# A change to a kernel

A Trainium2 kernel in Tile. Each change is traced through the code before it is run; then its result is given, and at the end why.

## The inputs

From the reference program:

~~~python
D_MODEL = 1024
BATCH = 1
SEQ = 1024
DEPTH = 1
PLE_DIM = 256
D_FF = 2816
EPS = 1e-6
GLA_HEADS = 4
GLA_DK = 128
GLA_DV = 256
GLA_LOWRANK = 16
GLA_TAU = 16.0
GLA_CHUNK = 64
DSA_HEADS = 8
DSA_LATENT = 128
IDX_HEADS = 8
IDX_DIM = 64
TOPK_MAX = 256
Q_BLOCK = 128
REL_BUCKETS = 32
REL_MAX_DIST = 128
IN_SIZES = (
    GLA_HEADS * GLA_DK,
    GLA_HEADS * GLA_DK,
    GLA_HEADS * GLA_DV,
    GLA_HEADS * GLA_DV,
    GLA_LOWRANK,
    DSA_HEADS * DSA_LATENT,
    DSA_LATENT,
    IDX_HEADS * IDX_DIM,
    IDX_DIM,
    IDX_HEADS,
    2 * D_MODEL,
)
D_IN = sum(IN_SIZES)
kernel_name = "gla_dsa_parallel_hybrid_macaron"
_drawn_inputs = setup_inputs
def setup_inputs(seed: int = 0) -> dict:
    key = jax.random.key(seed)
    ks = jax.random.split(key, 24)
    L, D, F = DEPTH, D_MODEL, D_FF
    def dense(k, shape, fan_in):
        return jax.random.normal(k, shape, jnp.float32) * (fan_in ** -0.5)
    def gain(k, shape):
        return 1.0 + 0.05 * jax.random.normal(k, shape, jnp.float32)
    return {
        "x": jax.random.normal(ks[0], (BATCH, SEQ, D), jnp.float32),
        "p": jax.random.normal(ks[1], (DEPTH, BATCH, SEQ, PLE_DIM), jnp.float32),
        "ffn1_norm": gain(ks[2], (L, D)),
        "ffn1_w_in": dense(ks[3], (L, D, 2 * F), D),
        "ffn1_w_out": dense(ks[4], (L, F, D), F),
        "mix_norm": gain(ks[5], (L, D)),
        "mix_w_in": dense(ks[6], (L, D, D_IN), D),
        "gla_alpha_w": dense(ks[7], (L, GLA_LOWRANK, GLA_HEADS * GLA_DK), GLA_LOWRANK),
        "gla_alpha_b": 0.1 * jax.random.normal(ks[8], (L, GLA_HEADS * GLA_DK), jnp.float32),
        "gla_out_norm": gain(ks[9], (L, GLA_HEADS * GLA_DV)),
        "gla_w_out": dense(ks[10], (L, GLA_HEADS * GLA_DV, D), GLA_HEADS * GLA_DV),
        "ckv_norm": gain(ks[11], (L, DSA_LATENT)),
        "dsa_w_out": dense(ks[12], (L, DSA_HEADS * DSA_LATENT, D), DSA_HEADS * DSA_LATENT),
        "rel_bias": 0.5 * jax.random.normal(ks[13], (REL_BUCKETS, DSA_HEADS), jnp.float32),
        "mix_w_out": dense(ks[14], (L, D, D), D),
        "ffn2_norm": gain(ks[15], (L, D)),
        "ffn2_w_in": dense(ks[16], (L, D, 2 * F), D),
        "ffn2_w_out": dense(ks[17], (L, F, D), F),
        "ple_norm": gain(ks[18], (L, D)),
        "ple_w_gate": dense(ks[19], (L, D, D), D),
        "ple_w_proj": dense(ks[20], (L, PLE_DIM, D), PLE_DIM),
        "final_norm": gain(ks[21], (D,)),
    }
def setup_inputs(seed=0):
    import zlib
    import numpy as np
    out = dict(_drawn_inputs(seed))
    spreads = {}
    factors = {'gla_alpha_b': 4.714,
     'gla_out_norm': 11.206,
     'ckv_norm': 8.0,
     'ffn2_norm': 3.299,
     'ple_norm': 55.328}
    for name, (base, spread) in spreads.items():
        noise = np.random.default_rng([zlib.crc32(name.encode()), seed]).standard_normal(out[name].shape)
        drawn = base * np.exp(spread * noise) if base else spread * noise
        out[name] = __import__('jax').numpy.asarray(drawn.astype(out[name].dtype))
    for name, factor in factors.items():
        out[name] = (out[name] * factor).astype(out[name].dtype)
    return out
~~~

## The kernel

This version passes the check below. Parts that the changes do not touch are left out, as marked.

~~~python
import math
from contextlib import ExitStack
import numpy as np
import concourse.bass as bass
import concourse.tile as tile
from concourse import mybir
F32 = mybir.dt.float32
FR = mybir.dt.float32r
U8 = mybir.dt.uint8
I32 = mybir.dt.int32
AF = mybir.ActivationFunctionType
ALU = mybir.AluOpType
AX = mybir.AxisListType
NOSYNC = mybir.DependencyInfo(mybir.DependencyClass.NoSync, mybir.DependencyReason.DATA)
PSUM = bass.MemoryType.PSUM
DRAM = bass.MemoryType.DRAM
P = 128
T = 1024
KD = 8
NF = 22
KP = KD // 2
FP = NF // 2
ROLE = (0, 2, 1, 3)
SETS = [(ROLE[r], list(range(r))) for r in (1, 2, 3)]
SETS += [(ROLE[k % 4], list(range(k, k + 4))) for k in range(FP - 4)]
SETS += [(ROLE[k % 4], list(range(k, FP))) for k in (FP - 3, FP - 1, FP - 2, FP - 4)]
EARLY = 3
TURN = [(i + 3) % FP for i in range(FP)]
PLAIN = 3
EPS = 1e-6
TOPK_PACE = 8.4
FILL_EARLY = 0
AFTER = 3
H = 4
LEVELS = (1, 2, 4, 8, 16, 32, 64)
AH = 8
SCALE = 128.0 ** -0.5
LOW31 = 2 ** 31 - 1
TINY = 2.0 ** -126
SIGNED = 6
TOPK_ROUND = 5.0
FUTURE = -2.0e38
NEG = -1.0e30
SEVEN = (1, 6, 7, 5, 4, 2, 3)
BLOCK = {1: 0, 2: 1, 4: 2, 5: 3, 6: 4, 7: 5, 3: 6}
G1, GM, G2, GP, GF, GO = (8 * i for i in range(6))
GAB, GCK, NG = 48, 52, 53
MISC, IQ, DKV, GQ, GK, GV, DQ, GR, GT = 0, 1, 5, 6, 10, 14, 22, 30, 38
def F(ap):
    return ap.bitcast(F32)
class Layer:
    def __init__(self, tc, a):
        self.tc, self.nc, self.a = tc, tc.nc, a
        self.pe = None
        self.te, self.ve, self.ac, self.pl = (_InOrder(tc, getattr(tc.nc, e)) for e in ("tensor", "vector", "scalar", "gpsimd"))
    def pool(self, name, bufs=1, side=None, space=None):
        kw = {}
        if space is not None:
            kw["space"] = space
        if space is not DRAM:
            kw["reuse_waits"] = "tile"
        if side is not None:
            kw["side"] = side
        cm = self.tc.tile_pool(name=name, bufs=bufs, **kw)
        return cm
    def unit(self, pool, tag, name, dtype=F32, bufs=None, shape=(P, T)):
        kw = {} if bufs is None else {"bufs": bufs}
        return pool.tile(list(shape), dtype, tag=tag, name=name, **kw)
    def banks(self, **tags):
        if self.pe is not None:
            self.pe.close()
        self.pe = ExitStack()
        self.pp = self.pe.enter_context(self.pool("ps" + "".join(tags), space=PSUM))
        self.tags = tags
        self.turn = {"d": 0, "s": 0}
    def psum(self, shape, dtype, tag=None, name=None):
        if tag in self.tags:
            return self.pp.tile(shape, dtype, tag=tag, name=name, bufs=self.tags[tag])
        more = {"d": "e", "s": "t"}[tag]
        own = {"d": 2, "s": 1}[tag]
        n = own + self.tags.get(more, 0)
        i = self.turn[tag]
        self.turn[tag] = (i + 1) % n
        if i < own:
            return self.pg.tile(shape, dtype, tag=tag, name=name, bufs=own)
        return self.pp.tile(shape, dtype, tag=more, name=name, bufs=self.tags[more])
    def weight(self, src, kt, small=None, ac=None, eng=None):
        nc = self.nc
        def tile_(tag, dtype):
            if small is not None:
                return small.tile([P, kt * P], dtype, tag="m", name=tag)
            return self.wp.tile([P, kt * P], dtype, tag=tag, name=tag, bufs=2)
# ... lines 93 to 95 left out
        wl = tile_("wl", FR)
        (ac or nc.scalar).activation(wh, raw, AF.Copy)
        (eng or self.weng).tensor_tensor(wl, raw, F(wh), op=ALU.subtract)
        return wh, wl
    def dense(self, src, kt, xs, w=None, halves=(0, 1), te=None, mid=None):
        te = te or self.nc.tensor
        wh, wl = w or self.weight(src, kt)
        ps = {h: self.psum([P, 512], F32, tag="d", name="pd") for h in halves}
        for k in range(kt):
            xh, xl = xs[k]
            ks = slice(k * P, (k + 1) * P)
            for w, moving in ((wh, (xh, xl)), (wl, (xh,))):
                for h in halves:
                    hs = slice(h * 512, h * 512 + 512)
                    for x in moving:
                        te.matmul(ps[h], w[:, ks], x[:, hs],
                                         start=(k == 0 and w is wh and x is xh),
                                         stop=(k == kt - 1 and w is wl))
            if mid is not None and k == kt - 3:
                next(mid, None)
        return [(slice(h * 512, h * 512 + 512), ps[h]) for h in halves]
    def split(self, src, pool, tag, gain=None, ac=None, eng=None):
        ac, eng = ac or self.nc.scalar, eng or self.nc.vector
        xh = pool.tile([P, T], FR, tag=tag, name="xh")
        xl = pool.tile([P, T], FR, tag=tag, name="xl")
        if gain is None:
            ac.activation(xh, src, AF.Copy)
            eng.tensor_tensor(xl, src, F(xh), op=ALU.subtract)
        else:
            g = self.gains[:, gain:gain + 1]
            ac.activation(xh, src, AF.Copy, scale=g)
            eng.scalar_tensor_tensor(xl, src, g, F(xh), op0=ALU.mult, op1=ALU.subtract)
        return xh, xl
    def rfactor(self, ss, n, out, direct=True, c0=0, c1=8):
        for _ in self.rsteps(ss, n, out, self.nc.tensor, direct, c0, c1):
            pass
    def rsteps(self, ss, n, out, te, direct=True, c0=0, c1=8):
        nc = self.nc
        nb = c1 - c0
        r = self.rp.tile([P, 8], F32, tag="r8", name="r8", bufs=2)[:, :nb]
        for a in range(c0, c1, 4):
            pt = self.psum([P, 4, P], F32, tag="s", name="pstat")
            for c in range(4):
                te.transpose(pt[:, c, :], ss[:, (a + c) * P:(a + c + 1) * P], self.ident)
            nc.vector.tensor_reduce(r[:, a - c0:a - c0 + 4], pt, axis=AX.X, op=ALU.add)
        nc.vector.tensor_scalar(r, r, 1.0 / n, EPS, op0=ALU.mult, op1=ALU.add)
        nc.gpsimd.tensor_tensor(r, r, self.mhalf[:, :nb], op=ALU.pow)
        if direct:
            dg = ss[:, c0 * P:c1 * P]
            nc.vector.tensor_tensor(dg.rearrange("p (c t) -> p c t", c=nb),
                                    self.ident[:, None, :].broadcast_to([P, nb, P]),
                                    r[:, :, None].broadcast_to([P, nb, P]), op=ALU.mult)
            yield
            for a in range(0, nb * P, 512):
                ps = self.psum([P, 512], F32, tag="s", name="pr")
                te.matmul(ps, self.ones, dg[:, a:a + 512], start=True, stop=True)
                nc.scalar.activation(out[:, c0 * P + a:c0 * P + a + 512], ps, AF.Copy)
            return
        pt = self.psum([P, 512], F32, tag="s", name="pr")
        te.transpose(pt[:nb, :P], r, self.ident)
        rt = self.rp.tile([P, P], F32, tag="rt", name="rt", bufs=1)
        nc.vector.tensor_copy(rt[:nb, :], pt[:nb, :P])
        row = self.dr.tile([nb, P], F32, name="d_r")
# ... lines 159 to 161 left out
    def sums7(self, src, plain):
        nc = self.nc
        raw = self.wp.tile([P, 8, P], F32, tag="wr", name="wr", bufs=2)
        nc.sync.dma_start(raw[:, :4, :].rearrange("p a b -> p (a b)"), src)
        if not plain:
            a21, a11, a12, a22, s1, s2, s3, s4 = (raw[:, i, :] for i in range(8))
            add, sub = ALU.add, ALU.subtract
            for o, x, y, op in ((s1, a21, a22, add), (s2, s1, a11, sub), (s3, a11, a21, sub), (s4, a12, s2, sub)):
                self.pl.tensor_tensor(o, x, y, op=op)
        return raw, slice(0, 4) if plain else slice(1, 8)
    def split7(self, raw, use):
        nc = self.nc
        n = use.stop - use.start
        wh = self.wp.tile([P, n, P], FR, tag="wh", name="wh", bufs=2)
        wl = self.wp.tile([P, n, P], FR, tag="wl", name="wl", bufs=2)
        self.ac.activation(wh, raw[:, use, :], AF.Copy)
        self.ve.tensor_tensor(wl, raw[:, use, :], F(wh), op=ALU.subtract)
        return wh, wl
    def seven(self, w, xs, ps, first, last):
        wh, wl = w
        for p in SEVEN:
            i, x = BLOCK[p], xs[p]
            for ww, half in ((wh, 0), (wh, 1), (wl, 0)):
                self.te.matmul(ps[p], ww[:, i, :], x[:, half * 512:half * 512 + 512],
                                      start=first and ww is wh and half == 0, stop=last and ww is wl)
    def begin(self, steps):
        raws = [self.sums7(*steps[i]) for i in range(2)]
        ready = [self.split7(*r) for r in raws]
        return [self.sums7(*steps[2])], ready
    def part(self, src, pool, tag, eng, ac=None):
        o = pool.tile([P, T], FR, tag=tag, name="xo")
        (ac or self.ac).activation(o[:, :512], src, AF.Copy)
        eng.tensor_tensor(o[:, 512:], src, F(o[:, :512]), op=ALU.subtract)
        return o
    def diffs(self, pool, b1, b2, *eng):
        lo, hi = slice(0, 512), slice(512, 1024)
        t1, t2, t3, t4 = (pool.tile([P, 512], F32, tag="m", name="m") for _ in range(4))
        for e, o, x, y in zip(eng, (t1, t3, t2, t4), (b1[:, hi], b2[:, hi], b2[:, hi], b2[:, lo]),
                              (b1[:, lo], b1[:, hi], t1, t2)):
            e.tensor_tensor(o, x, y, op=ALU.subtract)
        return t1, t2, t3, t4
    def load(self, pool, src, *tiles):
        b = []
        for j in tiles:
            t = pool.tile([P, T], F32, tag="t", name="b")
            self.nc.sync.dma_start(t, src[j])
            b.append(t)
        return b
    def combine(self, ps, pool):
        m1, u2, u3 = (pool.tile([P, 512], F32, tag="m", name="m") for _ in range(3))
        self.ac.activation(m1, ps[1], AF.Copy)
        self.ve.tensor_tensor(u2, m1, ps[6], op=ALU.add)
        self.ve.tensor_tensor(u3, u2, ps[7], op=ALU.add)
        return m1, u2, u3
    def outputs(self, ps, pool, g, u):
        lo, hi = slice(0, 512), slice(512, 1024)
        m1, u2, u3 = self.combine(ps, pool)
        for o, x, p in ((u[:, hi], u3, 5), (g[:, hi], u2, 5), (u[:, lo], u3, 4), (g[:, lo], m1, 2),
                        (g[:, hi], g[:, hi], 3)):
            self.ve.tensor_tensor(o, x, ps[p], op=ALU.add)
    def ffn(self, hs, xs, R, w_in, w_out, gain, gain2, d, pool, xa, follow):
        nc = self.nc
        hid = d["hid"]
        R, rs = R
# ... lines 226 to 229 left out
        self.first, follow = [], list(follow)
        xin, ops, made = {}, {}, []
        def ahead():
            ready.append(self.split7(*raws.pop(0)))
            if steps[self.at:]:
                raws.append(self.sums7(*steps[self.at]))
                self.at += 1
        def m():
            return pool.tile([P, 512], F32, tag="m", name="m")
        def sums(b1, b2, eng):
            return self.diffs(pool, b1, b2, self.ve, self.pl, eng, self.pl)
        def load(src, *tiles):
            return self.load(pool, src, *tiles)
        def early(kp):
            b = []
            for j in (2 * kp, 2 * kp + 1):
                t = pool.tile([P, T], F32, tag="t", name="xs")
                self.ve.scalar_tensor_tensor(t, hs[j], self.gains[:, gain + j:gain + j + 1], R,
                                               op0=ALU.mult, op1=ALU.mult)
                nc.sync.dma_start(d["xn"][j], t)
                b.append(t)
            t1, t2, t3, t4 = sums(*b, self.pl)
            nc.sync.dma_start(d["t4"][kp], t4)
            yield
            xin[kp] = {p: self.part(t, pool, "xb", self.ve) for p, t in ((6, t2), (7, t3), (5, t1))}
        def late(kp):
            b1, b2 = load(d["xn"], 2 * kp, 2 * kp + 1)
            t4 = m()
            nc.sync.dma_start(t4, d["t4"][kp])
            for p, t in ((1, b1[:, lo]), (4, t4), (2, b2[:, lo]), (3, b2[:, hi])):
                xin[kp][p] = self.part(t, xa, "x", self.pl if p > 3 else self.ve)
        def parts(i, *todo):
            for p, t in todo:
                ops.setdefault(i, {})[p] = self.part(t, *((xa, "x") if p < 5 else (pool, "xb")), self.ve)
# ... lines 264 to 288 left out
        def banks(keys):
            return {p: self.psum([P, 512], F32, tag="d", name="pd") for p in keys}
        for f in range(NF):
            for kp in range(KP):
# ... lines 293 to 314 left out
                if kp == KP - 1:
                    g = pool.tile([P, T], F32, tag="t", name="g")
                    u = pool.tile([P, T], F32, tag="t", name="u")
# ... lines 318 to 374 left out
    def norm(self, hs, xs_pool, gain, tpool, ordered):
        nc = self.nc
        ve, ac, pl = (self.ve, self.ac, self.pl) if ordered else (nc.vector, nc.scalar, nc.gpsimd)
        xs = []
        parts = [self.unit(self.rp, "ss", "ss", bufs=1), self.unit(tpool, "t", "ss")]
        R = self.unit(self.rp, "R", "R", bufs=1)
        def take(j):
            xs.append(self.split(hs[j], xs_pool, "x", gain + j, ac, ve))
            ss = parts[j % 2]
            if j < 2:
                ac.activation(ss, hs[j], AF.Square)
            else:
                sq = self.unit(tpool, "t", "sq")
                ac.activation(sq, hs[j], AF.Square)
                (ve if j % 2 or j > 3 else pl).tensor_tensor(ss, ss, sq, op=ALU.add)
            if j == KD - 1:
                ve.tensor_tensor(parts[0], parts[0], parts[1], op=ALU.add)
        return xs, take, R, self.rsteps(parts[0], T, R, self.te)
    def run(self):
# ... lines 394 to 401 left out
        for nm, n in (("h", 8), ("q", 4), ("k", 4), ("v", 8), ("sgr", 8), ("dq", 8), ("gate", 16),
                      ("og", 8), ("od", 8), ("hid", NF), ("xn", KD)):
            d[nm] = [dr.tile([P, T], F32, name=f"d_{nm}{i}") for i in range(n)]
        d["t4"] = [dr.tile([P, 512], F32, name=f"d_t4{i}") for i in range(KP)]
        d["ts"] = [dr.tile([P, T], F32, name=f"d_ts{i}") for i in range(2 * EARLY)]
        d["dkv"] = dr.tile([P, T], F32, name="d_dkv")
        d["bias"] = dr.tile([P, AH, 256], F32, name="d_bias")
        d["rel"] = dr.tile([AH, 384], F32, name="d_rel")
# ... lines 410 to 416 left out
        self.gains = cp.tile([P, NG], F32, name="gains")
        nc.sync.dma_start(self.gains, a["gains"])
        self.first, self.at = self.begin([(a["w1i"][0, kp], True) for kp in range(3)]), 3
        hs = []
        for j in range(KD):
            hj = self.unit(fp, f"h{j}", f"h{j}")
            nc.sync.dma_start(hj, a["xT"][j])
            hs.append(hj)
        self.ident = cp.tile([P, P], F32, name="ident")
        nc.sync.dma_start(self.ident, a["consts"][:, 0:128])
        self.ones = cp.tile([P, P], F32, name="ones")
        nc.vector.memset(self.ones, 1.0)
        self.mhalf = cp.tile([P, 8], F32, name="mhalf")
        nc.vector.memset(self.mhalf, -0.5)
        xs, take, R, rs = self.norm(hs, xp, G1, fp, False)
        for j in range(KD):
            take(j)
        xs, R, rs = self.ffn(hs, xs, (R, rs), a["w1i"], a["w1o"], G1, GM, d, fp, xp, (a["wm"][MISC], a["wm"][IQ]))
        for j in range(KD):
            nc.sync.dma_start(d["h"][j], hs[j])
        ef.close()
        self.banks(e=2, t=3)
        ek = ExitStack()
        mk = ek.enter_context(self.pool("mk"))
        em = ExitStack()
        mv = em.enter_context(self.pool("mv", side="right"))
        self.mixer_in(xs, (R, rs), d, mk, mv)
        self.banks(qk=3, pv=1, t=1)
        ea = ExitStack()
        at = ea.enter_context(self.pool("at"))
        gates = [(GT + i, d["gate"][i], AF.Sigmoid) for i in range(16)]
        self.weave(self.latent(d, mk, at), self.project(gates[:16 - AFTER], xs, R, mv, te=self.te),
                   16 - AFTER, 36 * AH // 2, FILL_EARLY)
        ea.close()
        ek.close()
        ey = ExitStack()
        yp = ey.enter_context(self.pool("y", bufs=16))
        hp = ey.enter_context(self.pool("h2"))
        og, first = self.linear_parts(d, yp, hp)
        self.te.last = self.mark
        for _ in self.project(gates[16 - AFTER:], xs, R, mv, te=self.te):
            pass
        em.close()
        ex.close()
        self.banks(e=5)
        self.weng = nc.vector
        ef = ExitStack()
        fp = _Tagged(ef.enter_context(self.pool("f2")), {"xb": 12, "t": 4, "m": 7})
        hs, xs, R, rs = self.mixer_out(d, og, first, yp, hp, fp)
        xs, R, rs = self.ffn(hs, xs, (R, rs), a["w2i"], a["w2o"], G2, GP, d, fp, yp, (a["wpg"][0], a["wpg"][1]))
        pxs = []
        for j in range(2):
            pj = self.unit(fp, "t", "pj")
            nc.sync.dma_start(pj, a["pT"][j])
            pxs.append(self.split(pj, fp, "xb"))
        ss = self.unit(fp, "xb", "ss")
        Rf = self.unit(fp, "xb", "Rf")
        for half in range(2):
            cs = slice(half * 512, half * 512 + 512)
            def pair(n, **kw):
                (_, pg), = self.dense(a["wpg"][n], KD, xs, halves=(half,), **kw)
                (_, pp), = self.dense(None, 2, pxs, w=self.weight(a["wpp"][n], 2, fp), halves=(half,))
                return pp, pg
            done = []
            if half == 0:
                done = [pair(0, te=self.te, w=self.first.pop(0))]
                next(rs)
                done.append(pair(1, te=self.te, w=self.first.pop(0), mid=rs))
            for n in range(KD):
                pp, pg = done.pop(0) if done else pair(n)
                t = self.unit(fp, "t", "t1")
                g, y = t[:, :512], t[:, 512:]
# ... lines 489 to 498 left out
            self.rfactor(ss, T, Rf, c0=4 * half, c1=4 * half + 4)
            for n in range(KD):
                h = hs[n][:, cs]
                nc.vector.scalar_tensor_tensor(h, h, self.gains[:, GF + n:GF + n + 1], Rf[:, cs],
                                               op0=ALU.mult, op1=ALU.mult)
                nc.sync.dma_start(a["out"][n][:, cs], h)
        ef.close()
        ey.close()
        ew.close()
        self.pe.close()
        es.close()
    def weave(self, first, second, n, price, early):
        done, marks, self.mark = 0.0, [], None
        for got in first:
            done += got
            while len(marks) < n and done >= price * len(marks) / n - early:
                marks.append(self.mark)
        for mark in marks:
            self.te.last = mark
            next(second)
    def mixer_in(self, xs, R, d, mk, mv):
        nc, a = self.nc, self.a
        wm = a["wm"]
        R, rs = R
        cm = mk.tile([P, P], F32, name="cm")
        nc.sync.dma_start(cm, a["consts"][:, 256:384])
        self.m1 = mk.tile([P, 256], F32, name="m1")
        nc.sync.dma_start(self.m1, a["consts"][:, 384:640])
        eg = ExitStack()
        mi = eg.enter_context(self.pool("mi"))
        ei = ExitStack()
        mx = ei.enter_context(self.pool("mx"))
        def proj(i, **kw):
            return self.dense(wm[i], KD, xs, **kw)
        first = [proj(MISC, te=self.te, w=self.first.pop(0))]
        next(rs)
        first.append(proj(IQ, te=self.te, w=self.first.pop(0), mid=rs))
        self.weng = nc.gpsimd
        self.misc = misc = mi.tile([P, T], F32, name="misc")
        for hs, pm in first[0]:
            nc.vector.tensor_tensor(misc[:, hs], pm, R[:, hs], op=ALU.mult)
        zero = mv.tile([P, T], F32, tag="ev", name="zero", bufs=2)
        nc.vector.memset(zero, 0.0)
        kst = mx.tile([P, T], FR, name="kst")
        kz0 = mx.tile([P, T], FR, name="kz0")
        kz1 = mx.tile([P, T], FR, name="kz1")
        klo = mx.tile([P, T], FR, tag="rl", name="klo", bufs=2)
        lo, hi = slice(0, 64), slice(64, 128)
        nc.scalar.activation(kst[lo], misc[lo], AF.Copy)
        nc.scalar.activation(kz0[lo], misc[lo], AF.Copy)
        nc.scalar.activation(kz0[hi], zero[hi], AF.Copy)
        nc.scalar.activation(kz1[lo], zero[lo], AF.Copy)
        nc.vector.tensor_tensor(klo[lo], misc[lo], F(kst[lo]), op=ALU.subtract)
        nc.sync.dma_start(F(kst[hi]), F(klo[lo]))
        nc.sync.dma_start(F(kz1[hi]), F(kz0[lo]))
        iw = mx.tile([P, 8, 8], F32, name="iw")
        sc = [None, None] + [mk.tile([P, (b + 1) * P], F32, name=f"sc{b}") for b in range(2, 8)]
        self.sc = sc
        def index_query(n):
            q = mv.tile([P, T], F32, tag="ev", name="iq", bufs=2)
            for hs, pq in proj(IQ + n) if n else first[1]:
                nc.vector.tensor_tensor(q[:, hs], pq, R[:, hs], op=ALU.mult)
            qh = [mx.tile([P, T], FR, tag="qh", name="qh", bufs=4) for _ in range(2)]
            ql = mx.tile([P, T], FR, tag="ql", name="ql", bufs=2)
            nc.scalar.activation(qh[0][lo], q[lo], AF.Copy)
            nc.scalar.activation(qh[1][hi], q[hi], AF.Copy)
            nc.vector.tensor_tensor(ql[lo], q[lo], F(qh[0][lo]), op=ALU.subtract)
            nc.vector.tensor_tensor(ql[hi], q[hi], F(qh[1][hi]), op=ALU.subtract)
            nc.sync.dma_start(F(qh[0][hi]), F(qh[0][lo]))
            nc.sync.dma_start(F(qh[1][lo]), F(qh[1][hi]))
            return qh, ql
        def index_score(n, qh, ql):
            for b in range(2, 8):
                nk = (b + 1) * P
                bs = slice(b * P, (b + 1) * P)
                for i in range(2):
                    h = 2 * n + i
                    cols = [(c, min(c + 512, nk)) for c in range(0, nk, 512)]
                    if b == 4:
                        cols = [(0, 384), (384, 640)]
                    pss = [self.psum([P, 512], F32, tag="s", name="psc") for _ in cols]
                    for (c0, c1), ps in zip(cols, pss):
                        nc.tensor.matmul(ps[:, :c1 - c0], qh[i][:, bs], kst[:, c0:c1], start=True, stop=False)
                    for (c0, c1), ps in zip(cols, pss):
                        nc.tensor.matmul(ps[:, :c1 - c0], ql[:, bs], (kz0, kz1)[i][:, c0:c1], start=False, stop=True)
                    r = mx.tile([P, T], F32, tag="rl", name="relu", bufs=2)
                    for (c0, c1), ps in zip(cols, pss):
                        nc.scalar.activation(r[:, c0:c1], ps[:, :c1 - c0], AF.Relu)
                    w = iw[:, b, h:h + 1]
                    if h == 0:
                        nc.vector.tensor_scalar(sc[b], r[:, :nk], w, None, op0=ALU.mult)
                    else:
                        nc.vector.scalar_tensor_tensor(sc[b], r[:, :nk], w, sc[b], op0=ALU.mult, op1=ALU.add)
        iq = [index_query(0)]
        for g in range(2):
            pt = self.psum([P, 4, P], F32, tag="s", name="ptr")
            for c in range(4):
                b = g * 4 + c
                nc.tensor.transpose(pt[:, c, :], misc[:, b * P:(b + 1) * P], self.ident)
            nc.vector.tensor_scalar(iw[:, g * 4:g * 4 + 4, :], pt[:, :, 96:104], 8.0 ** -0.5, 64.0 ** -0.5,
                                    op0=ALU.mult, op1=ALU.mult)
        for n in range(1, 4):
            iq.append(index_query(n))
            index_score(n - 1, *iq[n - 1])
        dkv = mv.tile([P, T], F32, tag="ev", name="dkv", bufs=2)
# ... lines 604 to 607 left out
        ei.close()
        rounds = self.topk(sc, cm, mv)
        todo = []
        for h in range(H):
# ... lines 612 to 617 left out
        spent = 0.0
        for t, _ in enumerate(self.project(todo, xs, R, mv)):
            while spent < TOPK_PACE * (t + 1):
                got = next(rounds, None)
                if got is None:
                    break
                spent += got
            if t < 24 and t % 6 == 5:
                while next(gla):
                    pass
        for _ in rounds:
            pass
        eg.close()
    def topk(self, sc, cm, mv):
# ... lines 632 to 634 left out
        def small(name, dtype=F32):
            return mv.tile([P, 6], dtype, name=f"k_{name}")
# ... lines 637 to 639 left out
        junk = [mv.tile([P, T], U8, name=f"k_junk{i}") for i in range(2)]
# ... lines 641 to 661 left out
        def update(bit, signed):
            c = slice(SIGNED - 2, 6) if signed else slice(0, SIGNED - 2)
            ve.tensor_tensor(t[:, c], s[:, c], thr[:, c], op=ALU.is_ge)
            ve.tensor_scalar(inc[:, c], t[:, c], -2.0 ** 31 if bit == 31 else 2.0 ** bit, None, op0=ALU.mult)
            ve.tensor_tensor(key[:, c], key[:, c], inc[:, c], op=ALU.bitwise_or)
            if bit == 31:
                ve.tensor_scalar(flip[:, c], key[:, c], 31, None, op0=ALU.arith_shift_right)
                ve.tensor_scalar(flip[:, c], flip[:, c], LOW31, None, op0=ALU.bitwise_xor)
                ve.tensor_scalar(flip[:, c], flip[:, c], LOW31 if signed else -2 ** 31, None,
                                 op0=ALU.bitwise_and if signed else ALU.bitwise_or)
# ... lines 672 to 707 left out
        for b in bl:
            n, c = (b + 1) * P, slice(b - 2, b - 1)
            le = junk[:, :n]
            eq, cum = (mv.tile([P, T], F32, tag="ev", name=nm, bufs=2)[:, :n] for nm in ("eq", "cum"))
# ... lines 712 to 719 left out
    def project(self, todo, xs, R, mv, te=None):
        nc = self.nc
        for w, dst, kind in todo:
            z = mv.tile([P, T], F32, tag="ev", name="z", bufs=2)
            for hs, pz in self.dense(self.a["wm"][w], KD, xs, te=te):
                nc.scalar.activation(z[:, hs], pz, AF.Copy, scale=SCALE if kind == "q" else 1.0)
            nc.gpsimd.tensor_tensor(z, z, R, op=ALU.mult)
            if kind is not None and kind != "q":
                nc.scalar.activation(z, z, kind)
            nc.sync.dma_start(dst, z)
            yield 10.4
    def gla(self, d, gp):
        nc, a = self.nc, self.a
        c8 = "p (c t) -> p c t"
        lm = gp.tile([P, len(LEVELS), 64], U8, name="lm")
        lf = gp.tile([P, len(LEVELS) * 64], F32, tag="A", name="lf", bufs=1)
        nc.sync.dma_start(lf, a["consts"][:, 1024:])
        nc.vector.tensor_copy(lm, lf.rearrange("p (l t) -> p l t", t=64))
        aw = gp.tile([P, H * P], F32, name="aw")
        nc.sync.dma_start(aw, a["alpha_w"])
        BUFS = {"e": 3, "X": 2, "o": 2}
        def u(tag, shape=(P, T), dtype=F32):
            return gp.tile(list(shape), dtype, tag=tag, name=f"g_{tag}", bufs=BUFS.get(tag, 1))
        def quarters(n=P):
            for g in range(2):
                yield slice(g * 4, g * 4 + 4), self.psum([P, 4, n], F32, tag="s", name="pq"), range(4 * g, 4 * g + 4)
        for h in range(H):
# ... lines 747 to 764 left out
            V = u("V", shape=(P, 8, 256))
# ... lines 766 to 773 left out
            A = u("A", shape=(P, 8, P))
# ... lines 775 to 780 left out
            for li, m in enumerate(LEVELS):
                nn = T // (2 * m)
                v3 = lambda t: t.rearrange("p (n j) -> p n j", j=2 * m)
                E, X = u("e"), u("X")
# ... lines 785 to 803 left out
            dec = gp.tile([P, 8], F32, tag="dec", name="dec", bufs=2)
# ... lines 805 to 814 left out
            for gs, pt, cc in quarters():
                for i, c in enumerate(cc):
                    nc.tensor.transpose(pt[:, i, :], k[:, c * P:(c + 1) * P], self.ident)
                nc.scalar.activation(kt[:, gs, :], pt, AF.Copy)
            yield 0.9
            S = u("S", shape=(P, 8, 256))
            for c in range(7):
                pu = self.psum([P, 512], F32, tag="s", name="pu")
                nc.tensor.matmul(pu[:, :256], kt[:, c, :], V[:, c, :], start=True, stop=True)
                if c == 0:
                    nc.vector.tensor_copy(S[:, 1, :], pu[:, :256])
                else:
                    nc.vector.scalar_tensor_tensor(S[:, c + 1, :], S[:, c, :], dec[:, c:c + 1], pu[:, :256],
                                                   op0=ALU.mult, op1=ALU.add)
            yield 3.0
            sq = [u("ss"), u("e")]
            os = []
            for half in range(2):
                es = slice(half * P, (half + 1) * P)
                o = u("o", shape=(P, 8, P))
                for gs, po, cc in quarters():
                    for i, c in enumerate(cc):
                        cs = slice(c * P, (c + 1) * P)
                        nc.tensor.matmul(po[:, i, :], V[:, c, es], A[:, c, :], start=True, stop=(c == 0))
                        if c:
                            nc.tensor.matmul(po[:, i, :], S[:, c, es], q[:, cs], start=False, stop=True)
                    nc.scalar.activation(o[:, gs, :], po, AF.Copy)
                o = o.rearrange("p c t -> p (c t)")
                nc.scalar.activation(sq[half], o, AF.Square)
                if half:
                    nc.gpsimd.tensor_tensor(sq[0], sq[0], sq[1], op=ALU.add)
                os.append(o)
                yield 3.4
            Ro = u("X")
            self.rfactor(sq[0], 2 * P, Ro, direct=False)
            for half in range(2):
                j = 2 * h + half
                o = os[half]
                sg = u("vt")
                nc.sync.dma_start(sg, d["sgr"][j])
                nc.vector.scalar_tensor_tensor(o, o, self.gains[:, GO + j:GO + j + 1], Ro,
                                               op0=ALU.mult, op1=ALU.mult)
                nc.gpsimd.tensor_tensor(o, o, sg, op=ALU.mult)
                nc.sync.dma_start(d["og"][j], o)
            yield 0
    def latent(self, d, mk, at):
        nc, a = self.nc, self.a
        BUFS = {"l": 5, "pt": 4, "q": 4, "ct": 2}
        def u(tag, shape=(P, T), dtype=F32):
            return at.tile(list(shape), dtype, tag=tag, name=f"a_{tag}", bufs=BUFS.get(tag, 1))
        rel = u("l")
        nc.sync.dma_start(rel[:, :P], a["rel"])
        oh = u("l")
        nc.sync.dma_start(oh[:, :384], a["consts"][:, 640:1024])
        J = u("l")[:, :P]
        nc.sync.dma_start(J, a["consts"][:, 128:256])
        pr = self.psum([P, 512], F32, tag="s", name="pr")
        nc.tensor.matmul(pr[:, :384], rel[:, :P], oh[:, :384], start=True, stop=True)
        rv = u("l")
        nc.vector.tensor_copy(rv[:, :384], pr[:, :384])
        nc.sync.dma_start(d["rel"], rv[:AH, :384])
        X = u("pt", shape=(P, 4, 256))
        X2 = u("pt", shape=(P, 4, 256))
        dd = d["rel"][:, :]
        for g, x in enumerate((X, X2)):
            nc.sync.dma_start(x, bass.AP(dd.tensor, dd.offset + g * 4 * 384, [[1, P], [384, 4], [1, 256]]))
        bs = [u("l", shape=(P, 4, 256)) for _ in range(2)]
        for h in range(AH):
            pr = self.psum([P, 512], F32, tag="s", name="pr")
            nc.tensor.matmul(pr[:, :256], J, (X, X2)[h // 4][:, h % 4, :], start=True, stop=True)
            nc.scalar.activation(bs[h // 4][:, h % 4, :], pr[:, :256], AF.Copy)
        for g in range(2):
            nc.sync.dma_start(d["bias"][:, g * 4:g * 4 + 4, :], bs[g])
        yield 0
        dkv = u("l")
        nc.sync.dma_start(dkv, d["dkv"])
        ss = u("l")
        nc.scalar.activation(ss, dkv, AF.Square)
        Rc = u("l")
        self.rfactor(ss, P, Rc)
        nc.vector.scalar_tensor_tensor(dkv, dkv, self.gains[:, GCK:GCK + 1], Rc, op0=ALU.mult, op1=ALU.mult)
        cth, ctl = self.split(dkv, _Tagged(at, BUFS), "ct")
        ckh = at.tile([P, 8, P], FR, name="ckh")
        ckl = at.tile([P, 8, P], FR, name="ckl")
        for g in range(2):
            pt = self.psum([P, 4, P], F32, tag="s", name="ptc")
            for c in range(4):
                cc = g * 4 + c
                nc.tensor.transpose(pt[:, c, :], dkv[:, cc * P:(cc + 1) * P], self.ident)
            gs = slice(g * 4, g * 4 + 4)
            nc.scalar.activation(ckh[:, gs, :], pt, AF.Copy)
            nc.vector.tensor_tensor(ckl[:, gs, :], pt, F(ckh[:, gs, :]), op=ALU.subtract)
        yield 0
        for pair in range(AH // 2):
            qs = []
            bias = at.tile([P, 2, 256], F32, tag="bias", name="bias", bufs=2)
            nc.sync.dma_start(bias, d["bias"][:, 2 * pair:2 * pair + 2, :])
            for i in range(2):
                dq = u("l")
                nc.sync.dma_start(dq, d["dq"][2 * pair + i])
                qs.append(self.split(dq, _Tagged(at, BUFS), "q", eng=nc.gpsimd))
            for b in range(8):
                nk = (b + 1) * P
                bs = slice(b * P, (b + 1) * P)
                far = max(nk - 256, 0)
                ls = []
                for i in range(2):
                    h = 2 * pair + i
                    qh, ql = qs[i]
                    cols = {4: [(0, 384), (384, 640)], 5: [(0, 512), (512, 768)], 6: [(0, 512), (512, 896)],
                            7: [(0, 512), (512, 1024)]}.get(b, [(0, nk)])
                    pss = [self.psum([P, 512], F32, tag="qk", name="pqk") for _ in cols]
                    for (c0, c1), ps in zip(cols, pss):
                        nc.tensor.matmul(ps[:, :c1 - c0], qh[:, bs], cth[:, c0:c1], start=True, stop=False)
                        nc.tensor.matmul(ps[:, :c1 - c0], qh[:, bs], ctl[:, c0:c1], start=False, stop=False)
                    for (c0, c1), ps in zip(cols, pss):
                        nc.tensor.matmul(ps[:, :c1 - c0], ql[:, bs], cth[:, c0:c1], start=False, stop=True)
                    nm = at.tile([P, 256], F32, tag="nm", name="nm", bufs=4)
                    nw = nk - far
# ... lines 934 to 936 left out
                    st = at.tile([P, 6], F32, tag="st", name="st", bufs=4)
                    parts = []
                    for (c0, c1), ps in zip(cols, pss):
                        f1 = min(c1, far)
                        if c0 < f1:
                            parts.append((c0, f1, ps[:, :f1 - c0], self.sc[b][:, c0:f1]))
                        n0 = max(c0, far)
                        if n0 < c1:
                            parts.append((n0, c1, ps[:, n0 - c0:c1 - c0], nm[:, n0 - far:c1 - far]))
                    for x, (c0, c1, p_, m_) in enumerate(parts):
                        nc.vector.tensor_tensor_reduce(out=l[:, c0:c1], in0=p_, in1=m_, scale=1.0,
                                                       scalar=(-3.4e38 if x == 0 else st[:, x - 1:x]),
                                                       op0=ALU.add, op1=ALU.max, accum_out=st[:, x:x + 1])
                    x = len(parts)
                    nc.vector.tensor_scalar(st[:, 4:5], st[:, x - 1:x], -SCALE, None, op0=ALU.mult)
                    nc.scalar.activation(l[:, :nk], l[:, :nk], AF.Exp, bias=st[:, 4:5], scale=SCALE,
                                         accum_out=st[:, 5:6])
                    nc.vector.reciprocal(st[:, 5:6], st[:, 5:6])
                    if i:
                        nc.scalar.activation(l[:, :nk], l[:, :nk], AF.Copy, scale=st[:, 5:6])
                    else:
                        nc.vector.tensor_scalar(l[:, :nk], l[:, :nk], st[:, 5:6], None, op0=ALU.mult)
                    ls.append(l)
                pv = self.psum([P, 512], F32, tag="pv", name="pv")
                for s0 in range(0, b + 1, 4):
                    s1 = min(s0 + 4, b + 1)
                    ph = u("pt", shape=(P, 4, 256), dtype=FR)
                    pl = u("pt", shape=(P, 4, 256), dtype=FR)
                    for s in range(s0, s1, 2):
                        e = min(s + 2, s1) - s
                        pt = self.psum([P, 2, 2, P], F32, tag="s", name="ptp")
                        for x in range(e):
                            for i in range(2):
                                nc.tensor.transpose(pt[:, x, i, :], ls[i][:, (s + x) * P:(s + x + 1) * P], self.ident)
                        src = pt[:, :e].rearrange("p a b c -> p a (b c)")
                        xs = slice(s - s0, s - s0 + e)
                        nc.scalar.activation(ph[:, xs, :], src, AF.Copy)
                        nc.vector.tensor_tensor(pl[:, xs, :], src, F(ph[:, xs, :]), op=ALU.subtract)
                    for s in range(s0, s1):
                        x = s - s0
                        nc.tensor.matmul(pv[:, :256], ckh[:, s, :], ph[:, x, :], start=(s == 0), stop=False)
                        nc.tensor.matmul(pv[:, :256], ckh[:, s, :], pl[:, x, :], start=False, stop=False)
                        ins = nc.tensor.matmul(pv[:, :256], ckl[:, s, :], ph[:, x, :], start=False, stop=(s == b))
                o = at.tile([P, 256], F32, tag="o", name="o", bufs=2)
                nc.scalar.activation(o, pv[:, :256], AF.Copy)
                for i in range(2):
                    nc.sync.dma_start(d["od"][2 * pair + i][:, bs], o[:, i * P:(i + 1) * P])
                self.mark = ins.ins.name
                yield b + 1
    def linear_parts(self, d, yp, hp):
        og = [hp.tile([P, T], F32, tag=f"h{j}", name="og") for j in range(KD)]
        for j in range(KD):
            self.nc.sync.dma_start(og[j], d["og"][j])
        lo, hi = slice(0, 512), slice(512, 1024)
        first = [{0: self.part(og[2 * kp][:, hi], yp, "x", self.ve)} for kp in range(KP)]
        for kp in range(KP):
            b1, b2 = og[2 * kp:2 * kp + 2]
            for p, t in ((1, b1[:, lo]), (2, b2[:, lo]), (3, b2[:, hi])):
                first[kp][p] = self.part(t, yp, "x", self.ve)
        return og, first
    def mixer_out(self, d, og, xin, yp, hp, fp):
        nc, a = self.nc, self.a
        lo, hi = slice(0, 512), slice(512, 1024)
        steps = [(a["wx"][n, kp], n == 0) for n in range(3 * KP) for kp in range(KP)]
        steps += [(a["w2i"][0, kp], True) for kp in range(3)]
        raws, ready = self.begin(steps)
        at = 3
        ys, hs, loads = [], [], {}
        def feed(kp, b):
            t1, t2, t3, t4 = self.diffs(fp, *b, self.ve, self.pl, self.ve, self.pl)
            new = [(1, b[0][:, lo]), (6, t2), (7, t3), (5, t1), (4, t4), (2, b[1][:, lo]), (3, b[1][:, hi])]
            return {p: self.part(t, *((yp, "x") if p < 5 else (fp, "xb")), self.ve) for p, t in new}
        for s in range(3 * KP * KP):
            q, n, kp = s // (KP * KP), s // KP % KP, s % KP
            if kp == 0:
                if s == KP:
                    self.turn["d"] = 0
                ps = {p: self.psum([P, 512], F32, tag="d", name="pd")
                      for p in ([(x, h) for x in range(2) for h in range(2)] if s == 0 else SEVEN)}
                if q < 2:
                    gates = []
                    for x in range(2):
                        g = self.unit(self.rp, ("ss", "R")[x], "gate", bufs=1)
                        nc.sync.dma_start(g, d["gate"][8 * q + 2 * n + x])
                        gates.append(g)
                if n == 0 and q:
                    xin = nxt
                if n == KP - 1:
                    nxt = []
            w = ready.pop(0)
            if s < KP:
                for i in range(2):
# ... lines 1029 to 1038 left out
            if kp == KP - 1:
                if q == 0:
                    out = [hp.tile([P, T], F32, tag=f"h{2 * n + x}", name="y") for x in range(2)]
                    ys += out
                elif q == 1:
                    out = [fp.tile([P, T], F32, tag="t", name="z") for x in range(2)]
# ... lines 1045 to 1086 left out
            if q == 2 and n == 0 and kp == 1:
                for t in range(KD):
                    hs.append(hp.tile([P, T], F32, tag=f"h{t}", name="h"))
# ... lines 1090 to 1095 left out
        self.first, self.at = (raws, ready), 3
        return hs, xs, R, rs
class _InOrder:
    def __init__(self, tc, eng):
        self.tc, self.eng, self.last = tc, eng, None
    def __getattr__(self, name):
        def call(*args, **kw):
            ins = getattr(self.eng, name)(*args, **kw)
            if self.last is not None:
                self.tc.add_manual_dep(ins.ins, self.last, NOSYNC, reason="program order")
            self.last = ins.ins.name
            return ins
        return call
class _Tagged:
    def __init__(self, pool, bufs):
        self.p, self.b = pool, bufs
    def tile(self, shape, dtype, tag=None, name=None, bufs=None):
        return self.p.tile(shape, dtype, tag=tag, name=name, bufs=bufs or self.b.get(tag, 1))
def _bucket(dist):
    d = np.maximum(dist, 0)
    ratio = np.maximum(d, 1).astype(np.float32) / np.float32(16)
    large = 16 + (np.log(ratio) / np.float32(math.log(8.0)) * np.float32(16)).astype(np.int32)
    return np.where(d < 16, d, np.minimum(large, 31))
# ... lines 1119 to 1134 left out
def _tiles(w, n):
    kt = w.shape[0] // P
    return np.ascontiguousarray(w.reshape(kt, P, n, P).transpose(2, 1, 0, 3).reshape(n, P, kt * P))
def _blocks(w, kp, n, pairs):
    w = w.reshape(kp, 2, P, 2, n, P) if pairs == "far" else w.reshape(kp, 2, P, n, 2, P).transpose(0, 1, 2, 4, 3, 5)
    w = w.transpose(4, 0, 2, 3, 1, 5)
    w = np.stack([w[:, :, :, 1, 0], w[:, :, :, 0, 0], w[:, :, :, 0, 1], w[:, :, :, 1, 1]], axis=3)
    return np.ascontiguousarray(w).reshape(n, kp, P, 4 * P)
def _cols(v):
    return v.reshape(-1, P).T
# ... lines 1145 to 1154 left out
    gq, gk, gv, gr, ga, dq, dkv, iq, ik, iw, gates = np.split(w, np.cumsum(sizes)[:-1].tolist(), axis=-1)
# ... lines 1156 to 1161 left out
    rel = np.zeros((P, P), np.float32)
# ... lines 1163 to 1173 left out
def kernel(**inputs):
# ... lines 1175 to 1178 left out
    aps = {n: nc.dram_tensor(n, v.shape, mybir.dt.from_np(v.dtype), kind="ExternalInput").ap()
           for n, v in arrays.items()}
    aps["out"] = nc.dram_tensor("out", (KD, P, T), F32, kind="ExternalOutput").ap()
# ... lines 1182 to 1187 left out
~~~

## The check

Each version is built for the chip and then run in the instruction-level simulator with its race detector on. The run must end, and the outputs must be finite and agree with the reference within bounds. A version can fail by a data race, a semaphore race, a deadlock, NaN or inf, wrong values, a read of memory that it has not written, or a refusal by the build. The simulator fills memory that was never written with NaN and refuses most reads of bytes that still belong to an earlier tile. Tile gives a tile its slot at its first write; tiles of one tag take their slots in the order in which the code first writes them, while other ready work may be reordered; a deadlock over slots is found when the kernel is built. The race detector takes semaphore waits and drains, with what follows from them, as order. Queue order serves between TensorE's matmuls and transposes, except in the row-tile case below; on another engine it does not order a compute instruction's write after an earlier compute instruction's read, whatever the distance. It also counts as data races, when nothing orders them, two engines on one PSUM bank and 32-partition quadrant, reads included; two matmuls from different row tiles of one tiling mode into one bank and quadrant; and two Pool instructions in which different Q7 cores both read or both write the same 16 partitions, the cores being counted from each operand's start partition. A wait on an engine's compute instruction covers its earlier compute instructions. Most reads of SBUF or PSUM bytes last written under another tensor's name are refused, padding included.

## Change 1, to the kernel above

~~~diff
--- before.py
+++ after.py
@@ -29,7 +29,8 @@
 PLAIN = 3
 EPS = 1e-6
 TOPK_PACE = 8.4
-FILL_EARLY = 0
+EARLY_FILL = 8
+LEAD = 3
 AFTER = 3
 H = 4
 LEVELS = (1, 2, 4, 8, 16, 32, 64)
@@ -51,7 +52,7 @@
 class Layer:
     def __init__(self, tc, a):
         self.tc, self.nc, self.a = tc, tc.nc, a
-        self.pe = None
+        self.pe, self.anchors = None, []
         self.te, self.ve, self.ac, self.pl = (_InOrder(tc, getattr(tc.nc, e)) for e in ("tensor", "vector", "scalar", "gpsimd"))
     def pool(self, name, bufs=1, side=None, space=None):
         kw = {}
@@ -104,6 +105,8 @@
         for k in range(kt):
             xh, xl = xs[k]
             ks = slice(k * P, (k + 1) * P)
+            if te is self.te and self.anchors:
+                te.last = self.anchors.pop(0) or te.last
             for w, moving in ((wh, (xh, xl)), (wl, (xh,))):
                 for h in halves:
                     hs = slice(h * 512, h * 512 + 512)
@@ -445,15 +448,14 @@
         ea = ExitStack()
         at = ea.enter_context(self.pool("at"))
         gates = [(GT + i, d["gate"][i], AF.Sigmoid) for i in range(16)]
-        self.weave(self.latent(d, mk, at), self.project(gates[:16 - AFTER], xs, R, mv, te=self.te),
-                   16 - AFTER, 36 * AH // 2, FILL_EARLY)
+        self.weave(self.latent(d, at), self.project(gates[:16 - AFTER], xs, R, mv, te=self.te), 16 - AFTER)
         ea.close()
         ek.close()
         ey = ExitStack()
         yp = ey.enter_context(self.pool("y", bufs=16))
         hp = ey.enter_context(self.pool("h2"))
         og, first = self.linear_parts(d, yp, hp)
-        self.te.last = self.mark
+        self.te.last = self.marks[-1]
         for _ in self.project(gates[16 - AFTER:], xs, R, mv, te=self.te):
             pass
         em.close()
@@ -507,15 +509,15 @@
         ew.close()
         self.pe.close()
         es.close()
-    def weave(self, first, second, n, price, early):
-        done, marks, self.mark = 0.0, [], None
-        for got in first:
-            done += got
-            while len(marks) < n and done >= price * len(marks) / n - early:
-                marks.append(self.mark)
-        for mark in marks:
-            self.te.last = mark
-            next(second)
+    def weave(self, first, second, n):
+        self.marks = []
+        for _ in first:
+            pass
+        end, m = len(self.marks), (n - LEAD) * KD
+        spread = [None if i < 0 else self.marks[i] for i in (int(i * end / m) - EARLY_FILL for i in range(m))]
+        self.anchors = [None] * (LEAD * KD) + spread
+        for _ in second:
+            pass
     def mixer_in(self, xs, R, d, mk, mv):
         nc, a = self.nc, self.a
         wm = a["wm"]
@@ -589,6 +591,7 @@
                         nc.vector.tensor_scalar(sc[b], r[:, :nk], w, None, op0=ALU.mult)
                     else:
                         nc.vector.scalar_tensor_tensor(sc[b], r[:, :nk], w, sc[b], op0=ALU.mult, op1=ALU.add)
+        self.near_bias(d, mx)
         iq = [index_query(0)]
         for g in range(2):
             pt = self.psum([P, 4, P], F32, tag="s", name="ptr")
@@ -857,35 +860,34 @@
                 nc.gpsimd.tensor_tensor(o, o, sg, op=ALU.mult)
                 nc.sync.dma_start(d["og"][j], o)
             yield 0
-    def latent(self, d, mk, at):
+    def near_bias(self, d, pool):
+        nc, a = self.nc, self.a
+        def u(shape=(P, T)):
+            return pool.tile(list(shape), F32, tag="bias", name="bias", bufs=3)
+        rel = u()
+        J, rel, oh = rel[:, :P], rel[:, P:2 * P], rel[:, 2 * P:2 * P + 384]
+        nc.sync.dma_start(J, a["consts"][:, 128:256])
+        nc.sync.dma_start(rel, a["rel"])
+        nc.sync.dma_start(oh, a["consts"][:, 640:1024])
+        pr = self.psum([P, 512], F32, tag="s", name="pr")
+        nc.tensor.matmul(pr[:, :384], rel, oh, start=True, stop=True)
+        rv = u()
+        nc.vector.tensor_copy(rv[:, :384], pr[:, :384])
+        nc.sync.dma_start(d["rel"], rv[:AH, :384])
+        dd = d["rel"][:, :]
+        for g in range(2):
+            x = u((P, 4, 256))
+            nc.sync.dma_start(x, bass.AP(dd.tensor, dd.offset + g * 4 * 384, [[1, P], [384, 4], [1, 256]]))
+            for h in range(4):
+                pr = self.psum([P, 512], F32, tag="s", name="pr")
+                nc.tensor.matmul(pr[:, :256], J, x[:, h, :], start=True, stop=True)
+                nc.scalar.activation(x[:, h, :], pr[:, :256], AF.Copy)
+            nc.sync.dma_start(d["bias"][:, g * 4:g * 4 + 4, :], x)
+    def latent(self, d, at):
         nc, a = self.nc, self.a
         BUFS = {"l": 5, "pt": 4, "q": 4, "ct": 2}
         def u(tag, shape=(P, T), dtype=F32):
             return at.tile(list(shape), dtype, tag=tag, name=f"a_{tag}", bufs=BUFS.get(tag, 1))
-        rel = u("l")
-        nc.sync.dma_start(rel[:, :P], a["rel"])
-        oh = u("l")
-        nc.sync.dma_start(oh[:, :384], a["consts"][:, 640:1024])
-        J = u("l")[:, :P]
-        nc.sync.dma_start(J, a["consts"][:, 128:256])
-        pr = self.psum([P, 512], F32, tag="s", name="pr")
-        nc.tensor.matmul(pr[:, :384], rel[:, :P], oh[:, :384], start=True, stop=True)
-        rv = u("l")
-        nc.vector.tensor_copy(rv[:, :384], pr[:, :384])
-        nc.sync.dma_start(d["rel"], rv[:AH, :384])
-        X = u("pt", shape=(P, 4, 256))
-        X2 = u("pt", shape=(P, 4, 256))
-        dd = d["rel"][:, :]
-        for g, x in enumerate((X, X2)):
-            nc.sync.dma_start(x, bass.AP(dd.tensor, dd.offset + g * 4 * 384, [[1, P], [384, 4], [1, 256]]))
-        bs = [u("l", shape=(P, 4, 256)) for _ in range(2)]
-        for h in range(AH):
-            pr = self.psum([P, 512], F32, tag="s", name="pr")
-            nc.tensor.matmul(pr[:, :256], J, (X, X2)[h // 4][:, h % 4, :], start=True, stop=True)
-            nc.scalar.activation(bs[h // 4][:, h % 4, :], pr[:, :256], AF.Copy)
-        for g in range(2):
-            nc.sync.dma_start(d["bias"][:, g * 4:g * 4 + 4, :], bs[g])
-        yield 0
         dkv = u("l")
         nc.sync.dma_start(dkv, d["dkv"])
         ss = u("l")
@@ -977,12 +979,12 @@
                         nc.tensor.matmul(pv[:, :256], ckh[:, s, :], ph[:, x, :], start=(s == 0), stop=False)
                         nc.tensor.matmul(pv[:, :256], ckh[:, s, :], pl[:, x, :], start=False, stop=False)
                         ins = nc.tensor.matmul(pv[:, :256], ckl[:, s, :], ph[:, x, :], start=False, stop=(s == b))
+                        self.marks.append(ins.ins.name)
                 o = at.tile([P, 256], F32, tag="o", name="o", bufs=2)
                 nc.scalar.activation(o, pv[:, :256], AF.Copy)
                 for i in range(2):
                     nc.sync.dma_start(d["od"][2 * pair + i][:, bs], o[:, i * P:(i + 1) * P])
-                self.mark = ins.ins.name
-                yield b + 1
+                yield
     def linear_parts(self, d, yp, hp):
         og = [hp.tile([P, T], F32, tag=f"h{j}", name="og") for j in range(KD)]
         for j in range(KD):
~~~

### Trace

1. Hunks in order.
- Constants: `FILL_EARLY` gives way to `EARLY_FILL = 8` and `LEAD = 3`.
- `__init__`: `self.anchors = []`.
- `dense`: with `te is self.te`, one anchor is popped per `k`, and it may replace `te.last`.
- `run`: new `latent` and `weave` arguments; the last three gates anchor at `self.marks[-1]`.
- `weave`: traces all of `latent`, builds an anchor list, then drains `project`.
- `mixer_in`: calls `near_bias(d, mx)` before `index_query(0)`.
- `near_bias`: new home of the bias table; tag "bias" with 3 slots of 4 KiB in `mx`, PSUM tag "s", DRAM `d["rel"]` and `d["bias"]`.
- `latent`: loses that block, `mk` and a yield; appends a mark per `s`.

2. Anchor counts. `latent` has 4 pairs, and each b gives b+1 marks, so 36 per pair and 144 in all. n = 16 - 3 = 13, so m = (13-3)*8 = 80. For i = 0 the index is -8, giving None; i = 4 gives 7-8 = -1, None; i = 5 gives 9-8 = 1; i = 40 gives 72-8 = 64; i = 79 gives 142-8 = 134. All are below 144. The list has 24 + 80 = 104 entries, and 13 gates times 8 `k` pops 104. The list is therefore empty before the last three gates and before every later `dense`. In `mixer_in`, the calls with `te=self.te` meet the empty list from `__init__`. No index fails and none is left over.

3. Can an anchor form a cycle? `te.last = self.anchors.pop(0) or te.last` makes the next matmul depend on a `latent` matmul. `latent` was fully traced first, and its instructions read nothing that the gate `project` writes: they take `d["dq"]`, `d["dkv"]`, `d["bias"]`, `self.sc`, `self.m1`, const-pool tiles such as `self.gains` and `self.ident`, and at-pool tiles. So edges run only from `latent` to gates.
   Slots could still close a loop. The gates use "d": with `banks(qk=3, pv=1, t=1)`, `self.tags.get("e", 0)` is 0, so n = 2 and both come from `pg`. `latent` uses "s" (own 1 plus t 1), "qk" and "pv". The gates use `wp` and "ev"; `latent` uses `at` and the small `rp` tiles of `rfactor`. No tag is shared, so a gate half done while waiting holds nothing that `latent` needs. PSUM is 2+1+3+1+1 = 8 banks, unchanged.

4. Replacing `te.last` drops the edge to the previous `k` matmul. Does accumulation in one "pd" tile lose its order? The matmuls of `k` and `k+1` write the same tile `ps[h]`, so Tile records a write-after-write dependency, and only the first carries `start`. Between groups, "d" tiles are first written in code order. `latent` matmuls placed between two k steps write other banks; the Trainium skill's PSUM page says that a `first_mm` clears only its own 2 KiB bank in the quadrants written. The open gate sums survive the interleaving.

5. `self.te.last = self.marks[-1]` names the last `ckl` matmul of pair 3, b = 7, the same instruction that `self.mark` held. `self.mark` has no other printed reader. `latent` prints no use of `mk`; lines 934 to 936 are left out and not guessed at.

6. `near_bias` operands. `J, rel, oh = rel[:, :P], rel[:, P:2 * P], rel[:, 2 * P:2 * P + 384]` evaluates the right side first, so all are views of one tile: columns 0-127, 128-255, 256-639. Three DMAs fill them: `consts[:, 128:256]`, `a["rel"]` (P by P), `consts[:, 640:1024]` (384 wide). The matmul writes 384 fp32, under one bank. `tensor_copy` by the Vector engine moves PSUM to SBUF, and `rv[:AH, :384]` goes to `d["rel"]`. Every byte read has been written under its own tile's name.

7. The slots of "bias": the tiles in first-write order are rel, rv, x for g = 0, x for g = 1, against 3 slots. The fourth must reuse one. The rel tile contains `J`, which the g = 1 matmuls read, and those matmuls need the fourth tile. If the fourth had to take rel's slot, it would wait on its own readers: a deadlock. Is the slot fixed by rotation? Tile's scheduler allocates from a pool of free slots. rv has its last reader in `nc.sync.dma_start(d["rel"], rv[:AH, :384])`, and the load of the fourth tile itself depends on that DMA through `d["rel"]`. rv's slot is therefore free by then and depends on nothing from the fourth tile; x for g = 0 is freed later too. `norm` shows a similar shape: `parts[1]`, of tag "t", outlives six later "sq" tiles, though that first pool's count is left out. The suspicion closes under free-slot allocation and is the main residual risk.

8. In-place bias: `matmul(pr[:, :256], J, x[:, h, :])` reads x, then `activation(x[:, h, :], pr[:, :256], AF.Copy)` overwrites that same slice. The activation reads `pr`, so it follows the matmul by a Tile wait, and it touches only slice h. The DMA to `d["bias"]` reads all four slices after the four activations. Group g holds heads 4g to 4g+3, as `bs[h // 4]` did, so values are unchanged. The read of `d["rel"]` ends at element 1536 + 127 + 3*384 + 255 = 3070, inside 8*384 = 3072.

9. `d["bias"]` comes from `dr`, and `latent` reads it by `d["bias"][:, 2 * pair:2 * pair + 2, :]` after tracing the write in `mixer_in`; Tile tracks the read after the write by tile. DMAs on one queue are not ordered in completion, as the Trainium skill's DMA page warns, so Tile's wait is what serves, and the dependency exists for both `d["rel"]` and `d["bias"]`.

10. PSUM in `near_bias`: under `banks(e=2, t=3)` "s" rotates over 1 + 3 banks. At the call `first[1]` still holds two "d" banks, which is another tag. Each `pr` has one matmul and one reader, then is free. No bank is shared by live tiles.

11. Space: `mx` held kst, kz0, kz1 (12 KiB), "rl" 8, "qh" 16, "ql" 8 and iw 256 B, about 44 KiB; now about 56 KiB. It is closed before the GLA stage, whose printed tiles alone (A 4, V 8, S 8, e 12, X 8, o 8, plus q, k, ss, vt and aw) come to about 66 KiB. Where that pool opens is in left-out lines, so the whole total cannot be formed, but the GLA stage appears the larger peak. `at` does not grow: "l" stays 5 and "pt" 4.

12. `latent` without its block starts with dkv, ss and Rc in "l", each written before being read. `weave` ignores yielded values, so the bare `yield` is harmless.

13. Weighing: no certain fault is met. The riskiest access is the fourth "bias" tile while `J` lives; it closes on rv's release through `nc.sync.dma_start(d["rel"], rv[:AH, :384])`. Next come the 12 KiB in `mx` and the hidden lines of `latent`. The forecast is a pass, with a build-time slot deadlock or lack of space as the remaining ways to fail.

Verdict before the run: it passes the check (chance of passing: 83 in 100).

### Result

The version passed the check.

## Why change 1 passed

A near version produced NaN or inf:

~~~text
NonfiniteError: d_gate12_115 has 131072 nan elements, 100%
~~~

From that version to this one (the hunks that bear on the fault; 4 others are left out):

~~~diff
--- before.py
+++ after.py
@@ -446,6 +449,5 @@
         at = ea.enter_context(self.pool("at"))
         gates = [(GT + i, d["gate"][i], AF.Sigmoid) for i in range(16)]
-        self.weave(self.latent(d, at), self.project(gates[:16 - AFTER], xs, R, mv, te=self.te),
-                   [max(0, i - LEAD + 0.5) * 36 * AH // 2 / (16 - AFTER - LEAD) for i in range(16 - AFTER)])
+        self.weave(self.latent(d, at), self.project(gates[:16 - AFTER], xs, R, mv, te=self.te), 16 - AFTER)
         ea.close()
         ek.close()
@@ -508,13 +510,13 @@
         self.pe.close()
         es.close()
-    def weave(self, first, second, starts):
-        done, marks, self.mark = 0.0, [], None
-        for got in first:
-            while len(marks) < len(starts) and done >= starts[len(marks)]:
-                marks.append(self.mark)
-            done += got
-        for mark in marks:
-            self.te.last = mark or self.te.last
-            next(second)
+    def weave(self, first, second, n):
+        self.marks = []
+        for _ in first:
+            pass
+        end, m = len(self.marks), (n - LEAD) * KD
+        spread = [None if i < 0 else self.marks[i] for i in (int(i * end / m) - EARLY_FILL for i in range(m))]
+        self.anchors = [None] * (LEAD * KD) + spread
+        for _ in second:
+            pass
     def mixer_in(self, xs, R, d, mk, mv):
         nc, a = self.nc, self.a
@@ -978,10 +980,10 @@
                         nc.tensor.matmul(pv[:, :256], ckh[:, s, :], pl[:, x, :], start=False, stop=False)
                         ins = nc.tensor.matmul(pv[:, :256], ckl[:, s, :], ph[:, x, :], start=False, stop=(s == b))
+                        self.marks.append(ins.ins.name)
                 o = at.tile([P, 256], F32, tag="o", name="o", bufs=2)
                 nc.scalar.activation(o, pv[:, :256], AF.Copy)
                 for i in range(2):
                     nc.sync.dma_start(d["od"][2 * pair + i][:, bs], o[:, i * P:(i + 1) * P])
-                self.mark = ins.ins.name
-                yield b + 1
+                yield
     def linear_parts(self, d, yp, hp):
         og = [hp.tile([P, T], F32, tag=f"h{j}", name="og") for j in range(KD)]
~~~

The place that could most easily have broken is the count of gate projections issued by `weave`. Thirteen gates, `gates[:16 - AFTER]`, must all be drawn from the generator. The new `for _ in second:` exhausts it, so every `nc.sync.dma_start(dst, z)` is issued, however many marks `latent` leaves.

The near version drew one gate per mark. Its starts run to max(0, 12 - 3 + 0.5) * 144 / 10 = 136.8, and it tested `done >= starts[len(marks)]` before `done += got`. `latent` yields b + 1, 36 per pair and 144 in all, but at the last yield (8) `done` was still 136. The thirteenth mark was therefore never appended, `next(second)` ran twelve times, and gate 12 was never projected.

The message fits: d_gate12 has 131072 = 128 × 1024 NaN elements, one whole tile. `mixer_out` loads it through `d["gate"][8 * q + 2 * n + x]` at q = 1, n = 2, x = 0.

The rule comes from the check's text: memory never written is NaN. The kernel before change 1 also drew one gate per mark, but was protected there: it added `got` first, and its last threshold, 144 * 12 / 13 ≈ 132.9, lies below 144.

On a chip. No chip run of this version is shown, and a pass in the simulator leaves that open.

The trace in hindsight. The forecast was right. Step 2 came closest to deciding it: 13 gates times 8 `k` steps give 104 pops against 24 + 80 anchors, which presumes the full drain that step 1 noted. No step asked whether every gate is issued, so the near version's failure was not weighed; the final step ranked the fourth "bias" tile riskiest instead. Step 7 rested on free-slot allocation, step 11 on a space total that cannot be formed, and step 5 on left-out lines of `latent`. The pass settles that this build met no slot deadlock and did not run out of space.

To carry over. When a change alters how one generator paces another, count the draws to the last trip, with the running sum as it stands when tested, and check that the second generator is exhausted.
